# Projection weights for shared K/V and Q re-tiled from 256-column halves to per-k chunks of 512 columns in a twelve-slot ring

A Trainium2 kernel in raw Bass, reviewed for correctness before it was run.

## The reference

~~~python
import jax
import jax.numpy as jnp
from jax import lax
D_MODEL = 1024
BATCH = 1
SEQ = 1024
DEPTH = 2
DEC_BATCH = 8
DEC_SEQ = 1
PAST_LEN = 1024
PAGE_SIZE = 128
N_POOL_LAYERS = DEPTH // 2
N_ATTN_LAYERS = DEPTH - N_POOL_LAYERS
POOL_WINDOWS = (2, 4, 8, 16)
POOL_GROUP_W = D_MODEL // len(POOL_WINDOWS)
POOL_HIST = max(POOL_WINDOWS) - 1
D_FF = 2816
CONV_W = 3
ATTN_GROUPS = ((128, 1), (512, 4), (2048, 16))
N_GROUPS = len(ATTN_GROUPS)
HEADS_PER_GROUP = 8
HEAD_DIM = 64
ROT_DIM = HEAD_DIM // 4
ROPE_THETA = 500000.0
ATTN_BLOCK = 128
NORM_EPS = 1e-6
NEG_INF = -1e30
kernel_name = "yoco_pool_dilated_decoder_step"
def rms_norm(x, g):
    xf = x.astype(jnp.float32)
    y = xf * lax.rsqrt(jnp.mean(xf * xf, axis=-1, keepdims=True) + NORM_EPS)
    return (y * g.astype(jnp.float32)).astype(x.dtype)
def rotary(x, pos):
    inv_freq = ROPE_THETA ** (-jnp.arange(0, ROT_DIM, 2, dtype=jnp.float32) / ROT_DIM)
    ang = pos.astype(jnp.float32)[:, None] * inv_freq[None, :]
    shape = (1, pos.shape[0]) + (1,) * (x.ndim - 3) + (ROT_DIM // 2,)
    cos = jnp.cos(ang).reshape(shape)
    sin = jnp.sin(ang).reshape(shape)
    xf = x.astype(jnp.float32)
    x1 = xf[..., : ROT_DIM // 2]
    x2 = xf[..., ROT_DIM // 2: ROT_DIM]
    out = jnp.concatenate([x1 * cos - x2 * sin, x2 * cos + x1 * sin, xf[..., ROT_DIM:]], axis=-1)
    return out.astype(x.dtype)
def pool_mixer(ext, n_hist, pos, w_pool, scale):
    B, L, D = ext.shape
    T = L - n_hist
    ef = ext.astype(jnp.float32)
    csum = jnp.concatenate([jnp.zeros((B, 1, D), jnp.float32), jnp.cumsum(ef, axis=1)], axis=1)
    hi = csum[:, n_hist + 1:]
    cur = ef[:, n_hist:]
    t_end = jnp.arange(T) + n_hist + 1
    parts = []
    for g, w in enumerate(POOL_WINDOWS):
        sl = slice(g * POOL_GROUP_W, (g + 1) * POOL_GROUP_W)
        lo = jnp.take(csum[..., sl], jnp.maximum(t_end - w, 0), axis=1)
        cnt = jnp.minimum(pos + 1, w).astype(jnp.float32)[None, :, None]
        parts.append((hi[..., sl] - lo) / cnt - cur[..., sl])
    d = jnp.stack(parts, axis=2)
    mixed = jnp.einsum('btgc,gce->btge', d, w_pool.astype(jnp.float32)).reshape(B, T, D)
    return (mixed * scale.astype(jnp.float32)).astype(ext.dtype)
def conv_ffn(x, hist, g, w_up, cw, cb, w_down):
    h = rms_norm(x, g)
    u = jnp.einsum('btd,df->btf', h, w_up)
    ext = jnp.concatenate([hist.astype(u.dtype), u], axis=1)
    T = u.shape[1]
    c = cb + sum(cw[j] * ext[:, j: j + T] for j in range(CONV_W))
    a, b = jnp.split(c, 2, axis=-1)
    out = jnp.einsum('btf,fd->btd', jax.nn.silu(a) * b, w_down)
    return out, ext[:, -(CONV_W - 1):]
def shared_kv(x, pos, g_kv, w_kv, k_gain):
    B, T, _ = x.shape
    kv = jnp.einsum('btd,de->bte', rms_norm(x, g_kv), w_kv)
    kv = kv.reshape(B, T, 2, N_GROUPS, HEADS_PER_GROUP, HEAD_DIM)
    k = rotary(rms_norm(kv[:, :, 0], k_gain), pos)
    return k, kv[:, :, 1]
def project_q(x, pos, g, w_q, q_gain):
    B, T, _ = x.shape
    q = jnp.einsum('btd,de->bte', rms_norm(x, g), w_q)
    q = q.reshape(B, T, N_GROUPS, HEADS_PER_GROUP, HEAD_DIM)
    return rotary(rms_norm(q, q_gain), pos) * (HEAD_DIM ** -0.5)
def dilated_prompt(q, k, v, dil, n_back):
    B, S, H, E = q.shape
    L = S // dil
    nb = -(-L // ATTN_BLOCK)
    Lp = nb * ATTN_BLOCK
    def blocks(a):
        a = a.reshape(B, L, dil, H, E)
        a = jnp.pad(a, ((0, 0), (0, Lp - L), (0, 0), (0, 0), (0, 0)))
        return a.reshape(B, nb, ATTN_BLOCK, dil, H, E)
    def with_prev(a):
        prev = jnp.concatenate([jnp.zeros_like(a[:, :1]), a[:, :-1]], axis=1)
        return jnp.concatenate([prev, a], axis=2)
    qb = blocks(q)
    kk = with_prev(blocks(k))
    vv = with_prev(blocks(v))
    s = jnp.einsum('bnqrhe,bnkrhe->bnrhqk', qb, kk).astype(jnp.float32)
    qi = jnp.arange(ATTN_BLOCK)[:, None] + ATTN_BLOCK
    ki = jnp.arange(2 * ATTN_BLOCK)[None, :]
    dist = qi - ki
    key_idx = jnp.arange(nb)[:, None, None] * ATTN_BLOCK - ATTN_BLOCK + ki[None]
    mask = ((dist >= 0) & (dist <= n_back))[None] & (key_idx >= 0)
    s = jnp.where(mask[None, :, None, None], s, NEG_INF)
    lse = jax.nn.logsumexp(s, axis=-1)
    p = jnp.exp(s - lse[..., None])
    o = jnp.einsum('bnrhqk,bnkrhe->bnqrhe', p, vv.astype(jnp.float32))
    o = o.reshape(B, Lp, dil, H, E)[:, :L].reshape(B, S, H, E)
    lse = jnp.transpose(lse, (0, 1, 4, 2, 3)).reshape(B, Lp, dil, H)[:, :L].reshape(B, S, H)
    return o, lse
def dilated_sample(q, k_buf, v_buf, k_new, v_new, dil, n_back):
    n_buf = k_buf.shape[1]
    T = q.shape[1]
    kext = jnp.concatenate([k_buf.astype(k_new.dtype), k_new], axis=1)
    vext = jnp.concatenate([v_buf.astype(v_new.dtype), v_new], axis=1)
    idx = n_buf + jnp.arange(T)[:, None] - dil * jnp.arange(n_back + 1)[None, :]
    valid = idx >= 0
    idx = jnp.maximum(idx, 0)
    kg = jnp.take(kext, idx, axis=1)
    vg = jnp.take(vext, idx, axis=1)
    s = jnp.einsum('bthe,btkhe->bthk', q, kg).astype(jnp.float32)
    s = jnp.where(valid[None, :, None, :], s, NEG_INF)
    lse = jax.nn.logsumexp(s, axis=-1)
    p = jnp.exp(s - lse[..., None])
    o = jnp.einsum('bthk,btkhe->bthe', p, vg.astype(jnp.float32))
    return o, lse
def dilated_mixer(q, k, v, kv_hist, w_o):
    B, T = q.shape[:2]
    outs, lses = [], []
    for g, (win, dil) in enumerate(ATTN_GROUPS):
        n_back = win // dil
        if kv_hist is None:
            o, lse = dilated_prompt(q[:, :, g], k[:, :, g], v[:, :, g], dil, n_back)
        else:
            buf = kv_hist[g]
            o, lse = dilated_sample(q[:, :, g], buf[:, :, 0], buf[:, :, 1], k[:, :, g], v[:, :, g], dil, n_back)
        outs.append(o)
        lses.append(lse)
    wts = jax.nn.softmax(jnp.stack(lses, axis=0), axis=0)
    o = jnp.sum(wts[..., None] * jnp.stack(outs, axis=0), axis=0)
    return jnp.einsum('bte,ed->btd', o.reshape(B, T, HEADS_PER_GROUP * HEAD_DIM).astype(q.dtype), w_o)
def trunk(x, pos, pool_hist, conv_hist, kv_hist, g_pool, w_pool, pool_scale, g_ffn, w_up, conv_w,
          conv_b, w_down, g_kv, w_kv, k_gain, g_attn, w_q, q_gain, w_o):
    B, T, _ = x.shape
    new_pool, new_conv = [], []
    k_sh = v_sh = None
    for layer in range(DEPTH):
        if layer < N_POOL_LAYERS:
            xn = rms_norm(x, g_pool[layer])
            if pool_hist is None:
                ext, n_hist = xn, 0
            else:
                ext = jnp.concatenate([pool_hist[layer].astype(xn.dtype), xn], axis=1)
                n_hist = pool_hist.shape[2]
            x = x + pool_mixer(ext, n_hist, pos, w_pool[layer], pool_scale[layer])
            new_pool.append(ext[:, -POOL_HIST:])
        else:
            if layer == N_POOL_LAYERS:
                k_sh, v_sh = shared_kv(x, pos, g_kv, w_kv, k_gain)
            j = layer - N_POOL_LAYERS
            q = project_q(x, pos, g_attn[j], w_q[j], q_gain[j])
            x = x + dilated_mixer(q, k_sh, v_sh, kv_hist, w_o[j])
        if conv_hist is None:
            hist = jnp.zeros((B, CONV_W - 1, 2 * D_FF), x.dtype)
        else:
            hist = conv_hist[layer]
        f_out, h_new = conv_ffn(x, hist, g_ffn[layer], w_up[layer], conv_w[layer], conv_b[layer], w_down[layer])
        x = x + f_out
        new_conv.append(h_new)
    kv_new = []
    for g, (win, _) in enumerate(ATTN_GROUPS):
        rows = jnp.stack([k_sh[:, :, g], v_sh[:, :, g]], axis=2)
        kv_new.append(rows[:, -min(win, T):] if kv_hist is None else rows)
    return x, jnp.stack(new_pool, axis=0), jnp.stack(new_conv, axis=0), kv_new
def setup_inputs(seed: int = 0) -> dict:
    key = jax.random.key(seed)
    ks = jax.random.split(key, 22)
    f32 = jnp.float32
    def nrm(k, shape, s):
        return jax.random.normal(k, shape, f32) * s
    qkv_w = N_GROUPS * HEADS_PER_GROUP * HEAD_DIM
    out_w = HEADS_PER_GROUP * HEAD_DIM
    kv_shape = lambda win: (DEC_BATCH, min(win, PAST_LEN), 2, HEADS_PER_GROUP, HEAD_DIM)
    return {
        'x_prompt': nrm(ks[0], (BATCH, SEQ, D_MODEL), 1.0),
        'x_sample': nrm(ks[1], (DEC_BATCH, DEC_SEQ, D_MODEL), 1.0),
        'state_pool': nrm(ks[2], (N_POOL_LAYERS, DEC_BATCH, POOL_HIST, D_MODEL), 1.0),
        'state_conv': nrm(ks[3], (DEPTH, DEC_BATCH, CONV_W - 1, 2 * D_FF), 1.0),
        'cache_kv_w128': nrm(ks[4], kv_shape(ATTN_GROUPS[0][0]), 1.0),
        'cache_kv_w512': nrm(ks[5], kv_shape(ATTN_GROUPS[1][0]), 1.0),
        'cache_kv_w2048': nrm(ks[6], kv_shape(ATTN_GROUPS[2][0]), 1.0),
        'g_pool': 1.0 + nrm(ks[7], (N_POOL_LAYERS, D_MODEL), 0.05),
        'w_pool': nrm(ks[8], (N_POOL_LAYERS, len(POOL_WINDOWS), POOL_GROUP_W, POOL_GROUP_W), POOL_GROUP_W ** -0.5),
        'pool_scale': 1.0 + nrm(ks[9], (N_POOL_LAYERS, D_MODEL), 0.05),
        'g_ffn': 1.0 + nrm(ks[10], (DEPTH, D_MODEL), 0.05),
        'w_up': nrm(ks[11], (DEPTH, D_MODEL, 2 * D_FF), D_MODEL ** -0.5),
        'conv_w': nrm(ks[12], (DEPTH, CONV_W, 2 * D_FF), CONV_W ** -0.5),
        'conv_b': nrm(ks[13], (DEPTH, 2 * D_FF), 0.01),
        'w_down': nrm(ks[14], (DEPTH, D_FF, D_MODEL), D_FF ** -0.5),
        'g_kv': 1.0 + nrm(ks[15], (D_MODEL,), 0.05),
        'w_kv': nrm(ks[16], (D_MODEL, 2 * qkv_w), D_MODEL ** -0.5),
        'k_gain': 1.0 + nrm(ks[17], (HEAD_DIM,), 0.05),
        'g_attn': 1.0 + nrm(ks[18], (N_ATTN_LAYERS, D_MODEL), 0.05),
        'w_q': nrm(ks[19], (N_ATTN_LAYERS, D_MODEL, qkv_w), D_MODEL ** -0.5),
        'q_gain': 1.0 + nrm(ks[20], (N_ATTN_LAYERS, HEAD_DIM), 0.05),
        'w_o': nrm(ks[21], (N_ATTN_LAYERS, out_w, D_MODEL), out_w ** -0.5),
    }
def reference(x_prompt, x_sample, state_pool, state_conv, cache_kv_w128, cache_kv_w512, cache_kv_w2048,
              g_pool, w_pool, pool_scale, g_ffn, w_up, conv_w, conv_b, w_down, g_kv, w_kv, k_gain,
              g_attn, w_q, q_gain, w_o):
    pos_p = jnp.arange(x_prompt.shape[1], dtype=jnp.int32)
    y_p, pool_p, conv_p, kv_p = trunk(x_prompt, pos_p, None, None, None, g_pool, w_pool, pool_scale,
                                      g_ffn, w_up, conv_w, conv_b, w_down, g_kv, w_kv, k_gain,
                                      g_attn, w_q, q_gain, w_o)
    pos_s = PAST_LEN + jnp.arange(x_sample.shape[1], dtype=jnp.int32)
    y_s, pool_s, conv_s, kv_s = trunk(x_sample, pos_s, state_pool, state_conv,
                                      (cache_kv_w128, cache_kv_w512, cache_kv_w2048),
                                      g_pool, w_pool, pool_scale, g_ffn, w_up, conv_w, conv_b, w_down,
                                      g_kv, w_kv, k_gain, g_attn, w_q, q_gain, w_o)
    return (y_p, y_s, pool_p, pool_s, conv_p, conv_s, kv_p[0], kv_s[0], kv_p[1], kv_s[1], kv_p[2], kv_s[2])
_drawn_inputs = setup_inputs
def setup_inputs(seed=0):
    import zlib
    import numpy as np
    out = dict(_drawn_inputs(seed))
    spreads = {}
    factors = {'conv_b': 6.611, 'g_attn': 8.0, 'q_gain': 8.0}
    for name, (base, spread) in spreads.items():
        noise = np.random.default_rng([zlib.crc32(name.encode()), seed]).standard_normal(out[name].shape)
        drawn = base * np.exp(spread * noise) if base else spread * noise
        out[name] = jnp.asarray(drawn.astype(out[name].dtype))
    for name, factor in factors.items():
        out[name] = (out[name] * factor).astype(out[name].dtype)
    return out
~~~

## The kernel before

This version passed the check below.

Parts that the change does not touch are left out, as marked.

~~~python
from contextlib import ExitStack
import numpy as np
import concourse.bass as bass
import concourse.mybir as mybir
P = 128
D = 1024
T = 1024
NS = 8
N = T + NS
NC = 3
NW = N // NC
HN = N // 2
HB = HN // 2
KH = D // P // 2
KC = D // P
F = 2816
NF = F // P
DW = 384
DEPTH = 2
HIST = 15
TAIL = HIST + NS
CT = 2 + NS
BW = 144
WINDOWS = (2, 4, 8, 16)
GROUPS = 3
HEADS = 8
HD = 64
QW = HEADS * HD
DIL = (1, 4, 16)
HW = QW // 2
OW = QW + 2 * HEADS
SK = 129 + 129 + 65
XS = 32 + NS
EPS = 1e-6
NEG = -1e30
# ... lines 36 to 38 left out
ALU = mybir.AluOpType
ACT = mybir.ActivationFunctionType
AX = mybir.AxisListType
G_POOL, G_SCALE, G_FFN, G_KV, G_ATTN = 0, KC, 2 * KC, 4 * KC, 5 * KC
def build(nc, a, o):
    with ExitStack() as ctx:
        def sem(name):
            return ctx.enter_context(nc.semaphore(name))
        def sb(name, shape, dt=F32, scope=ctx):
            return scope.enter_context(nc.sbuf_tensor(name, shape, dt))
        ps = ctx.enter_context(nc.psum_tensor("ps", [P, 8, 512], F32))
# ... lines 50 to 153 left out
        dxh, dxl = (tuple(t[:, i, :] for t in (a_, b) for i in range(4)) for a_, b in ((gdh, bxh), (gdl, bxl)))
        r2 = ExitStack()
        blocks.update({b: (sb("h" + b, [P, KH, HN], F32R, r2), sb("l" + b, [P, KH, HN], F32R, r2)) for b in ("T3", "B22", "T4")})
        w31 = sb("w31", [P, 2, 1024], F32R, r2)
        wa = sb("wa", [P, 2, 512], F32R, r2)
        rn_ = ExitStack()
        w0x = sb("w0x", [P, 2, 512], F32R, rn_)
        rn_.close()
        rn_ = ExitStack()
        gn = sb("gn", [P, HN], F32, rn_)
        rn_.close()
        sb("over_w0x", [P, 2, 512], F32, r2)
        s0 = sb("s0", [P, 512], F32, r2)
        r2.close()
        r2 = ExitStack()
        sb("over_w", [P, 6, 1024], F32, r2)
        xin = sb("xin", [P, 8, D], F32, r2)
        band = sb("band", [P, 2, 4, BW], F32, r2)
        xsin = sb("xsin", [NS, D], F32, r2)
        r2.close()
        r2 = ExitStack()
        wp1h = sb("wp1h", [P, KC, HW], F32R, r2)
        wp1l = sb("wp1l", [P, KC, HW], F32R, r2)
        sb("over_w1", [P, 2048], F32, r2)
        wp0h = sb("wp0h", [P, KC, HW], F32R, r2)
        wp0l = sb("wp0l", [P, KC, HW], F32R, r2)
        sb("over_u", [P, 36], F32, r2)
        wp2h = sb("wp2h", [P, KC, HW], F32R, r2)
        wp2l = sb("wp2l", [P, KC, HW], F32R, r2)
        sb("over_g", [P, 32], F32, r2)
        kn = sb("kn", [P, 3, QW], F32, r2)
        rot = sb("rot", [P, 2, 9, 16], F32, r2)
        hg = sb("hg", [P, 2, HD], F32, r2)
        hs = sb("hs", [P, 5, HEADS], F32, r2)
        r2.close()
        wph, wpl = (wp0h, wp1h, wp2h), (wp0l, wp1l, wp2l)
        r2 = ExitStack()
        sb("over_wp1", [P, 2 * KC, HW], F32, r2)
        mask = sb("mask", [P, 3, QW], BF16, r2)
        identb = sb("identb", [P, P], BF16, r2)
        maskf = sb("maskf", [P, 3, P], F32, r2)
        qt0 = sb("qt0", [P, QW], F32, r2)
        r2.close()
        kvt0 = rb[:, 0:2 * QW]
        r2 = ExitStack()
        oTh = sb("oTh", [P, 4, N], F32R, r2)
        oTl = sb("oTl", [P, 4, N], F32R, r2)
        r2b = ExitStack()
        qb = sb("qb", [P, 2, GROUPS, QW], F32, r2b)
        kc = sb("kc", [P, 3, QW], F32, r2b)
        vc = sb("vc", [P, GROUPS, QW], F32, r2b)
        prod = sb("prod", [P, 1, QW], F32, r2b)
        r2b.close()
        woh = sb("woh", [P, 4, D], F32R, r2)
        wol = sb("wol", [P, 4, D], F32R, r2)
        r2.close()
        sq_flat = sq[:, :, :].rearrange("p s n -> p (s n)")
# ... lines 211 to 227 left out
        kvs = nc.dram_tensor("kvs", [GROUPS, N, 2, QW], F32, kind="Internal").ap()
        qs = nc.dram_tensor("qs", [GROUPS, N, QW], F32, kind="Internal").ap()
        gs = nc.dram_tensor("gs", [DEPTH, NF, P, N], F32, kind="Internal").ap()
        gneg = nc.dram_tensor("gneg", [DEPTH, NF, P, HN], F32, kind="Internal").ap()
        tsum = nc.dram_tensor("tsum", [DEPTH, 4, NF // 2, P, HN], F32, kind="Internal").ap()
        wsum = nc.dram_tensor("wsum", [DEPTH, 4, F // 2, 512], F32, kind="Internal").ap()
        xsp = nc.dram_tensor("xsp", [KC, P, N], F32, kind="Internal").ap()
        os_ = nc.dram_tensor("os_", [GROUPS, T, OW], F32, kind="Internal").ap()
# ... lines 236 to 262 left out
        PRODUCTS = ("P1", "P6", "P7", "P4", "P5", "P3", "P2")
        NP = NF // 2
        NSTEPS = 7 * NP
        FRESH = (0, 4, 6)
        TARGETS = ((0, 1), (0, 0), (1, 0), (1, 1), (1, 0), (0, 0), (0, 1))
        QUADS = {3: 0, 4: 1, 5: 2, 6: 3}
        RESULT_AT = {3: 0, 5: 1, 6: 2}
# ... lines 270 to 347 left out
        block = ctx.enter_context(nc.Block())
        def wait(e, s, v):
            if not isinstance(v, int) or v > 0:
                e.wait_ge(s, v)
# ... lines 352 to 365 left out
        XORDER = ([d for d in range(KC)], [d // 2 + KH * (d % 2) for d in range(KC)])
        T2_B21 = [(b, j) for b in ("T2", "B21") for j in range(KH)]
        PAIRS = [(b, j) for j in range(KH) for b in ("B11", "T1", "B21", "T2")]
        SPLITS = [e + [(b, j) for b in ("T3", "B22", "T4") for j in range(KH)] for e in (
            [("B11", 0)] + [(b, j) for i in range(1, KH) for b, j in (("B11", i), ("T1", i - 1))] + [("T1", KH - 1)] + T2_B21,
            PAIRS)]
        SUMS = [e + [(t, j) for t in (3, 4) for j in range(KH)] for e in (
# ... lines 373 to 392 left out
        def act_square(act, L, i, d):
            S = split[2 * L]
# ... lines 395 to 407 left out
        def act_high(act, L, b, k):
# ... lines 409 to 414 left out
            if b == "B22":
                act.wait_ge(xb_m, KH * L + k + 1)
            nc.scalar.activation(blocks[b][0][:, k, :], src, ACT.Copy, scale=scale).then_inc(xb_h, 1)
        def act_scaled(act, L, k):
            act.wait_ge(*spilled(L, KH + k))
            act.wait_ge(split_sq, split[2 * L].sq + XORDER[L].index(KH + k) + 1)
            r = half(x[:, KH + k, :], 1)
            nc.scalar.activation(r, r, ACT.Copy, scale=xgain(L, KH + k)).then_inc(xb_m, 1)
        def dve_low(v, L, b, k):
            src, scale = {"B11": (half(x[:, k, :], 0), xgain(L, k)), "T1": (half(x[:, k, :], 0), xgain(L, k)),
# ... lines 425 to 429 left out
            nc.vector.scalar_tensor_tensor(out=lo, in0=src, scalar=scale, in1=hi.bitcast(F32), op0=ALU.mult,
                                           op1=ALU.subtract).then_inc(xb_l, 1)
        def dve_sum(v, L, t, k):
            l0, r0 = half(x[:, k, :], 0), half(x[:, k, :], 1)
# ... lines 434 to 444 left out
            else:
                v.wait_ge(*high_done(L, "T2", k))
                ins = nc.vector.scalar_tensor_tensor(out=l1, in0=l1, scalar=xgain(L, KH + k), in1=l0, op0=ALU.mult,
                                                     op1=ALU.subtract)
            ins.then_inc(xb_t, 1)
        def pool_split(g, S):
            for d in range(1, KC - 2):
# ... lines 452 to 455 left out
        CH = 16
# ... lines 457 to 539 left out
        def dve_start(v):
# ... lines 541 to 567 left out
            v.wait_ge(wp_h, 1)
            nc.vector.tensor_tensor(wl[:, 1:3, :], stage[:, 1:3, :], wh[:, 1:3, :].bitcast(F32), ALU.subtract).then_inc(wp_l, 1)
            def low(c):
                v.wait_ge(bd, c + 1)
                v.wait_ge(dif_h, c + 1)
                b = band_bank(c)
                nc.vector.scalar_tensor_tensor(
                    out=dl[:, c % 4, 0:T].rearrange("p (b n) -> p b n", b=2), in0=ps[:, b:b + 2, :],
                    scalar=gT[:, G_POOL + c:G_POOL + c + 1],
                    in1=dh[:, c % 4, 0:T].bitcast(F32).rearrange("p (b n) -> p b n", b=2), op0=ALU.mult,
                    op1=ALU.subtract).then_inc(dif_l, 1)
            def low_samples(c):
                v.wait_ge(ds_h, c + 1)
                nc.vector.tensor_tensor(dl[:, c % 4, T:N], hsum[:, c, :], dh[:, c % 4, T:N].bitcast(F32),
                                        ALU.subtract).then_inc(ds_l, 1)
            def samples():
                v.wait_ge(ds_pe, 1)
# ... lines 585 to 805 left out
        AH, AL = slice(0, 512), slice(512, 1024)
# ... lines 807 to 925 left out
        def dve_blocks(v, L):
            S = ffn[L]
# ... lines 928 to 1004 left out
        def act_blocks(act, S, Sx):
            L = S.L
# ... lines 1007 to 1189 left out
        TAILS = {(NF - 3, 0): (0, 1), (NF - 3, 1): (2, 3), (NF - 2, 0): (6, 7), (NF - 2, 1): (8, 9), (NF - 1, 0): (4,),
                 (NF, 0): (5, 10)}
        TAIL_ORDER = [q for some in TAILS.values() for q in some]
# ... lines 1193 to 1203 left out
        def act_conv_tails(act, L, S, some):
            for q in some:
# ... lines 1206 to 1211 left out
                cols = slice(q * 512, (q + 1) * 512)
                act.dma_start(o["conv_prompt"][L, 0][:, cols], ctm[0:2, i % 2, :]).then_inc(ct_out[i % 2], 16)
                act.dma_start(o["conv_sample"][L, :, 1, cols], ctm[2:CT, i % 2, :]).then_inc(ct_out[i % 2], 16)
        def dve_w_s31(v, S, f):
            for i in range(2):
# ... lines 1217 to 1225 left out
        def dve_c22(v, S, f):
# ... lines 1227 to 1230 left out
            nc.vector.scalar_tensor_tensor(out=cols2(ub[:, 2 + HN:2 + N]), in0=bank2(4), scalar=-1.0, in1=cols2(half(acc, 1)),
                                           op0=ALU.mult, op1=ALU.subtract).then_inc(f_cs, 1)
        def dve_c12(v, S, f):
            v.wait_ge(f_pr, product_done(S, f, "P3"))
# ... lines 1235 to 1260 left out
        def dve_ffn(v, L, S):
            def body(f, last):
                dve_norm(v, S, ua, 0, f - 1)
                dve_low_w(v, w24[:, 1, :], sq[:, 1, 0:1024], w24[:, 0, :], (f_hi, weights(S, f, "s24")), f_lo)
# ... lines 1265 to 1298 left out
        def dve_down(v, S, n):
# ... lines 1300 to 1304 left out
            v.wait_ge(f_dh, S.dh + 2 * n + 1)
            nc.vector.tensor_tensor(dwl[slot], dwr[slot], dwh[slot].bitcast(F32), ALU.subtract).then_inc(f_dl, 1)
            v.wait_ge(f_dh, S.dh + 2 * n + 2)
            if i == 1:
                ins = nc.vector.scalar_tensor_tensor(out=dxl[slot], in0=dxr[slot], scalar=-1.0, in1=dxh[slot].bitcast(F32),
                                                     op0=ALU.mult, op1=ALU.subtract)
            else:
                ins = nc.vector.tensor_tensor(dxl[slot], dxr[slot], dxh[slot].bitcast(F32), ALU.subtract)
            ins.then_inc(f_dl, 1)
        def act_down(act, S, n):
            i, slot = n // NP, slot_of(n)
            act.wait_ge(f_wd_in[n % 4], S.wd_in[n % 4] + 32 * (n // 4) + 32)
            act.wait_ge(*((f_pr, product_done(S, NF - 1, "P5" if n < 4 else "P4")) if n < 8 else step_done(S, n - 4)))
            nc.scalar.activation(dwh[slot], dwr[slot], ACT.Copy).then_inc(f_dh, 1)
            nc.scalar.activation(dxh[slot], dxr[slot], ACT.Copy, scale=-1.0 if i == 1 else 1.0).then_inc(f_dh, 1)
        def add_x(v, S, i, d):
            v.wait_ge(f_fin, S.fin + KH * i + d + 1)
            if i < 4:
                v.wait_ge(x_in, 16 * KC * 2 * S.L + 16 * KH * (i + 1))
            t = quadrant(x, i, d)
            nc.vector.tensor_tensor(cols2(t), cols2(t), bank2(2 * d), ALU.subtract if i in (2, 3, 4) else ALU.add).then_inc(f_xa, 1)
        SUM_ROUNDS = NF + 5
        W_ROUND = (0, 1, 3, 4, 6, 7, 9, 10, 12, 13, 15)
        W_LAGS = {0: 2, 1: 2, 2: 1, 3: 1, 4: 1, 5: 1}
        T_LAGS = {0: 2, 1: 1, NP: 2, NP + 1: 1, NP + 4: 1, NP + 5: 1}
# ... lines 1330 to 1389 left out
        def act_split_quad(act, S, Sx, i, d):
# ... lines 1391 to 1397 left out
            nc.scalar.activation(half(to, TARGETS[i][1]), quadrant(x, i, d), ACT.Square).then_inc(split_sq, 1)
            nc.scalar.activation(quadrant(xh, i, d), quadrant(x, i, d), ACT.Copy).then_inc(split_hi, 1)
        def added(j):
            return j + 1 - (1 if j < 4 else 2)
        def dve_split_quad(v, S, Sx, i, d):
            v.wait_ge(split_hi, Sx.hi + KH * QUADS[i] + d + 1)
            nc.vector.tensor_tensor(quadrant(xl, i, d), quadrant(x, i, d), quadrant(xh, i, d).bitcast(F32),
                                    ALU.subtract).then_inc(split_lo, 1)
        def pool_quads(g, Sx):
            for i in (3, 4, 5, 6):
# ... lines 1408 to 1448 left out
        def act_ffn(act, L, S):
            def tap(f, h):
# ... lines 1451 to 1455 left out
                nc.scalar.activation(c[:, :], u[:, 2:2 + N], ACT.Identity,
                                     bias=cbT[:, bass.ds(f + (L * 2 * NF + h * NF), 1)],
                                     scale=cwT[:, bass.ds(f + ((L * 3 + 2) * 2 * NF + h * NF), 1)]).then_inc(f_tap, 1)
                nc.scalar.activation(utail[:, bass.ds(f + h * NF, 1), :].rearrange("p o c -> p (o c)"), u[:, T:2 + N],
                                     ACT.Copy).then_inc(f_ut, 1)
# ... lines 1461 to 1463 left out
            def negated(f, h):
                act.wait_ge(f_prod, f + (S.prod + 1))
                nc.scalar.activation(gn[:, :], half(cb, h), ACT.Copy, scale=-1.0).then_inc(f_silu_ng, 1)
            def body(f, last, tails, h=1):
                act_copy_c21(act, S, f - 1)
                act_copy_e1(act, S, f)
# ... lines 1470 to 1507 left out
        RESULTS = ([[(1, (5, 6, 7))]], [[(1, (0, 1, 2, 3))], [(0, (0, 1, 2, 3))]], [[(0, (4, 5, 6, 7))], [(1, (4,))]])
# ... lines 1509 to 1534 left out
            e.wait_ge(wo_y_pe, KC + KH * r + d + 1)
            for dst, src in result_copies(r, d):
                if d % 2:
                    nc.vector.tensor_copy(dst, src).then_inc(y_v, 1)
                else:
                    nc.scalar.activation(dst, src, ACT.Copy).then_inc(y_a, 1)
        STORES = sum(2 * (len(p) + (r != 1)) for r, p in enumerate(RESULTS))
        def store_result(e, r, d):
            for i in (d - 1, d):
                result_copied(e, r, i)
            for parts in RESULTS[r]:
                for D1, tiles in parts:
                    cols = slice((KH * D1 + d - 1) * P, (KH * D1 + d + 1) * P)
                    e.dma_start(o["y_prompt"][0][tiles[0] * P:(tiles[-1] + 1) * P, cols].rearrange("(i p) n -> p i n", p=P),
                                yst[:, tiles[0]:tiles[-1] + 1, cols]).then_inc(y_out, 16)
            if r != 1:
                D1 = 1 if r == 0 else 0
                cols = slice((KH * D1 + d - 1) * P, (KH * D1 + d + 1) * P)
                e.dma_start(o["y_sample"][:, 0, cols], yst[0:NS, 8, cols]).then_inc(y_out, 16)
        MT = [P] * 8 + [NS]
        K0 = 5
        def pj_src(u, half, part, g, later):
            cols = slice(half * HW, (half + 1) * HW)
            if u == 1:
                w = a["w_q"][0].rearrange("(k p) (g n) -> g p k n", p=P, g=GROUPS)
            else:
                w = a["w_kv"].rearrange("(k p) (c g n) -> c g p k n", p=P, c=2, g=GROUPS)[u // 2]
            return w[later:][bass.ds(g, 1), :, 4 * part:4 * part + 4, cols].rearrange("o p k n -> p (o k) n")
        def sp_project(sp):
            S = ffn[0]
            def load(m, g, free=False):
                src = pj_src(m % 12 // 4, m % 4 // 2, m % 2, g, m // 12)
                if m >= 3 and not free:
                    sp.wait_ge(pj_l, 12 * g + (m - 2))
                sp.dma_start(stage[:, m % 3, :].rearrange("p (k n) -> p k n", k=4), src).then_inc(piece_in[m % 3], 16)
            def body(g, last):
                for u in range(3):
                    for t in range(9):
                        G = 27 * g + 9 * u + t
                        M = MT[t]
                        if u == 0 and t == 5:
                            sp.wait_ge(pj_l, 12 * g + 6)
                        if u == 2:
                            sp.wait_ge(pj_v, G + (K0 + 1))
                        else:
                            sp.wait_ge(pj_r, 5 * (18 * g + (9 if u else 0) + t + 1))
                        rows = slice(t * P, t * P + M)
                        dst = qs[bass.ds(g, 1), rows, :] if u == 1 else kvs[bass.ds(g, 1), rows, u // 2, :]
                        sp.dma_start(dst.rearrange("o p n -> (o p) n"), kn[0:M, t % 3, :]).then_inc(rows_out[t % 3], 16)
                        if last and u == 2 and t == 3:
                            sp_first_tiles(sp)
                        for m in {2: [4 * u + 7], 5: [4 * u + 8], 8: [4 * u + 9, 4 * u + 10]}.get(t, []):
                            if m < 12 or not last:
                                load(m, g, free=(m == 8))
            for m, n in ((1, NSTEPS - 1), (0, NSTEPS), (2, NSTEPS)):
                sp.wait_ge(f_dl, S.dl + 2 * n)
                load(m, 0)
            load(3, 0)
            sp.wait_ge(f_fin, S.fin + 7 * KH)
            sp.dma_start(rot[:, :, :, :], a["rot"]).then_inc(rows_out[0], 16)
            sp.dma_start(hg[:, 0, :], a["k_gain"].partition_broadcast(P)).then_inc(rows_out[1], 16)
            sp.dma_start(hg[:, 1, :], a["q_gain"][0].partition_broadcast(P)).then_inc(rows_out[2], 16)
            for m in range(4, 7):
                load(m, 0)
            with sp.Fori(0, GROUPS - 1) as g:
                body(g, False)
            body(GROUPS - 1, True)
        def first_pieces(e, act):
            S = ffn[0]
            e.wait_ge(f_kept, S.kept + 32 * NF)
            for m in range(4):
                pj_piece(e, 0, m, act)
        def pj_piece(e, g, m, act):
            u, H, part = m % 12 // 4, m // 2, m % 2
            gain = G_ATTN if u == 1 else G_KV
            if act:
                e.wait_ge(piece_in[m % 3], 64 * g + 16 * (m // 3 + 1))
                if H % 2:
                    wait(e, pj_half, 3 * g + (H - 1) // 2)
                else:
                    wait(e, pj_pe, 27 * g + (9 * ((H - 3) // 2 + 1) + 1))
            else:
                e.wait_ge(pj_h, 12 * g + m + 1)
            for i in range(4):
                k = 4 * part + i
                w = stage[:, m % 3, i * HW:(i + 1) * HW]
                sc_ = gT[:, gain + k:gain + k + 1]
                if act:
                    ins = nc.scalar.activation(wph[H % 3][:, k, :], w, ACT.Copy, scale=sc_)
                else:
                    ins = nc.vector.scalar_tensor_tensor(out=wpl[H % 3][:, k, :], in0=w, scalar=sc_,
                                                         in1=wph[H % 3][:, k, :].bitcast(F32), op0=ALU.mult, op1=ALU.subtract)
            ins.then_inc(pj_h if act else pj_l, 1)
        def pieces_at(u, t, last):
            if u == 2 and last:
                return []
            return {3: [4 * u + 4], 5: [4 * u + 5], 7: [4 * u + 6, 4 * u + 7]}.get(t, [])
        def act_project(act):
            act.wait_ge(f_fin, 7 * KH)
            act.wait_ge(pj_v, 1)
            act.wait_ge(pj_s, 1)
            nc.scalar.activation(rtok[:, :], rtmp[:, 0, :], ACT.Sqrt).then_inc(pj_a, 1)
            def sample_low(g, u):
                act.wait_ge(pj_v, 27 * g + 9 * u + K0 + 8)
                nc.scalar.activation(srow, ps[32:XS, 2, :], ACT.Copy).then_inc(pj_k, 1)
            def body(g, last):
                for u in range(3):
                    for t in range(9):
                        for m in pieces_at(u, t, last):
                            pj_piece(act, g, m, True)
                        M, G = MT[t], 27 * g + 9 * u + t
                        if u != 2:
                            Q = 18 * g + (9 if u else 0) + t
                            act.wait_ge(pj_pe, G + 1)
                            act.wait_ge(pj_v, K0)
                            act.wait_ge(pj_s, 7 * Q + 1)
                            if t == 8:
                                sample_low(g, u)
                                act.wait_ge(pj_k, 6 * g + 2 * u + 2)
                            nc.scalar.activation(sq[0:M, 0, 0:QW], srow if t == 8 else ps[0:M, t % 3, :], ACT.Square,
                                                 scale=rtok[0:M, t:t + 1]).then_inc(pj_sq, 1)
                            act.wait_ge(pj_s, 7 * Q + 3)
                            nc.scalar.activation(hs[0:M, 2, :], hs[0:M, 1, :], ACT.Sqrt).then_inc(pj_rt, 1)
                        elif t == 8:
                            act.wait_ge(pj_pe, G + 1)
                            sample_low(g, u)
            with act.Fori(0, GROUPS - 1) as g:
                body(g, False)
            body(GROUPS - 1, True)
        def dve_project(v):
# ... lines 1665 to 1667 left out
            newton(v, rtmp[:, 0, :], rtok[:, :], rtmp[:, 2, :], pj_v, 1, pj_a, 1)
            nc.vector.memset(xs[:, :, :].bitcast(F32), 0.0).then_inc(pj_x, 1)
            v.wait_ge(pj_x, 1)
            v.wait_ge(split_hi, split[1].hi + 4 * KH)
            nc.vector.tensor_copy(xs[:, :, 0:NS], xh[:, :, T:N].bitcast(F32)).then_inc(pj_x, 1)
            v.wait_ge(split_lo, split[1].lo + 4 * KH)
            nc.vector.tensor_copy(xs[:, :, 32:XS], xl[:, :, T:N].bitcast(F32)).then_inc(pj_x, 1)
            def sample_sum(g, u):
                v.wait_ge(pj_k, 6 * g + 2 * u + 1)
                nc.vector.tensor_tensor(srow, srow, ps[0:NS, 2, :], ALU.add).then_inc(pj_k, 1)
                v.wait_ge(pj_k, 6 * g + 2 * u + 2)
            def body(g, last):
                for u in range(3):
                    for t in range(9):
# ... lines 1682 to 1685 left out
                        M, G = MT[t], 27 * g + 9 * u + t
# ... lines 1687 to 1691 left out
                        if u == 2:
                            v.wait_ge(pj_pe, G + 1)
                            nc.vector.tensor_scalar(kn[0:M, b, :], row, rtok[0:M, t:t + 1], None,
                                                    ALU.mult).then_inc(pj_v, 1)
                        else:
                            Q = 18 * g + (9 if u else 0) + t
# ... lines 1698 to 1713 left out
        def dve_masks(v):
            v.wait_ge(in_mask, 16)
            nc.vector.tensor_copy(identb[:, :], ident[:, :]).then_inc(at_mk, 1)
            for m in range(3):
# ... lines 1718 to 1720 left out
                else:
                    ins = nc.vector.tensor_copy(mask[:, m, 0:2 * P].rearrange("p (w n) -> p w n", w=2),
                                                maskf[:, m, :].unsqueeze(1).to_broadcast([P, 2, P]))
                ins.then_inc(at_mk, 1)
        def pool_project(q):
            for i in range(3):
                q.wait_ge(rows_out[i], 16)
            half = HEADS * 8
            with q.Fori(0, GROUPS) as g:
                for u in (0, 1):
                    for t in range(9):
                        M, G, b = MT[t], 27 * g + 9 * u + t, t % 3
                        n = 5 * (18 * g + (9 if u else 0) + t)
                        row = kn[0:M, b, :].rearrange("p (h e) -> p h e", h=HEADS)
                        t1 = sq[0:M, 1, 0:2 * half].rearrange("p (h e) -> p h e", h=HEADS)
                        t2 = sq[0:M, 1, 2 * half:4 * half].rearrange("p (h e) -> p h e", h=HEADS)
                        def per_head(tab, w):
                            return tab.unsqueeze(1).to_broadcast([M, HEADS, w])
                        q.wait_ge(pj_v, G + (K0 + 1))
                        nc.gpsimd.tensor_tensor(row, row, per_head(hg[0:M, 1 if u else 0, :], HD), ALU.mult).then_inc(pj_r, 1)
                        q.wait_ge(pj_r, n + 1)
                        nc.gpsimd.tensor_tensor(t1, row[:, :, 0:16], per_head(rot[0:M, 0, t, :], 16), ALU.mult).then_inc(pj_r, 1)
                        nc.gpsimd.tensor_tensor(t2[:, :, 0:8], row[:, :, 8:16], per_head(rot[0:M, 1, t, 0:8], 8),
                                                ALU.mult).then_inc(pj_r, 1)
                        nc.gpsimd.tensor_tensor(t2[:, :, 8:16], row[:, :, 0:8], per_head(rot[0:M, 1, t, 8:16], 8),
                                                ALU.mult).then_inc(pj_r, 1)
                        q.wait_ge(pj_r, n + 4)
                        nc.gpsimd.tensor_tensor(row[:, :, 0:16], t1, t2, ALU.add).then_inc(pj_r, 1)
        def pe_project(pe):
            order = [(t, h) for t in range(7) for h in range(2)] + [(7, 0), (8, 0), (7, 1), (8, 1)]
            def body(g, first):
                for u in range(3):
                    for t, h in order:
                        start = first and u == 0
                        M, G, tok = MT[t], 27 * g + 9 * u + t, slice(t * P, t * P + MT[t])
                        if h == 0 and not (start and t < 3):
                            pe.wait_ge(pj_v, G + (K0 - 2))
                        W, Wt = wph[(2 * u + h) % 3], wpl[(2 * u + h) % 3]
                        for k in range(KC):
                            if t == 0 and k % 4 == 0:
                                pe.wait_ge(pj_l, 12 * g + 4 * u + 2 * h + k // 4 + 1)
                            if start and h == 0 and k == 0:
                                pe.wait_ge(split_lo, split[1].lo + KH * (3 if t < 4 else 4))
                                pe.wait_ge(f_xa, 6 * KH + (1, 1, 2)[t % 3])
                            if t == 8:
                                out = ps[0:XS, 2, h * HW:(h + 1) * HW]
                                pe.wait_ge(pj_x, 3)
                                pe.matmul(out, xs[:, k, :], W[:, k, :], start=(k == 0), stop=False)
                                mm = pe.matmul(out, xs[:, k, :], Wt[:, k, :], start=False, stop=(k == KC - 1))
                                continue
                            out = ps[0:M, t % 3, h * HW:(h + 1) * HW]
                            pe.matmul(out, xh[:, k, tok], W[:, k, :], start=(k == 0), stop=False)
                            pe.matmul(out, xh[:, k, tok], Wt[:, k, :], start=False, stop=False)
                            mm = pe.matmul(out, xl[:, k, tok], W[:, k, :], start=False, stop=(k == KC - 1))
                        if h == 1:
                            mm.then_inc(pj_pe, 1)
                        elif t == 8:
                            mm.then_inc(pj_half, 1)
                        if start and t == 0 and h == 1:
                            pe.wait_ge(split_acc, split[1].acc + 2 * KC - 2)
                            pe.wait_ge(f_xa, 7 * KH)
                            for i in range(9):
                                mm = pe.matmul(ps[0:MT[i], 7, i:i + 1], acc[:, i * P:i * P + MT[i]], ones[:, 0:1],
                                               start=True, stop=True)
                            mm.then_inc(pj_n, 1)
            body(0, True)
            with pe.Fori(1, GROUPS) as g:
                body(g, False)
        STEPS = [(0, n, 0, n > 0) for n in range(8)] + [(1, n, r, n > 0) for r in range(4) for n in range(2)] + \
            [(2, s, 0, False) for s in range(8)]
        ROWS = 16 + 16 * 9 * GROUPS
        NSTEP, NH = len(STEPS), 2 * len(STEPS)
        def tile_rows(src, s):
            g, n, r, _ = STEPS[s]
            if g == 0:
                return [(slice(0, P), src[n * P:(n + 1) * P, :])]
            if g == 1:
                return [(slice(0, P), src.rearrange("(m r) c -> r m c", r=4)[r, n * P:(n + 1) * P, :])]
            v = src.rearrange("(u r) c -> r u c", r=16)
            return [(slice(64 * e, 64 * e + 64), v[2 * n + e]) for e in range(2)]
# ... lines 1801 to 1810 left out
        KEYS = (P, P, 64)
        CACHES = ("cache_kv_w128", "cache_kv_w512", "cache_kv_w2048")
        ST = 3 * NS
        H_SC, H_NEW, H_SM = 3, 28, 33
        WIN = (128, 512, T)
        KV_PARTS = [(g, r, min(P, N - r), name) for g, name in enumerate(("kv_w128", "kv_w512", "kv_w2048"))
# ... lines 1817 to 1827 left out
        def sp_attention(sp):
            sp.wait_ge(pj_pe, 27 * GROUPS)
            def load_q(s):
                if s >= 2:
                    sp.wait_ge(at_tp, 2 * s - 3)
                for part, src in tile_rows(qs[STEPS[s][0], 0:T], s):
                    sp.dma_start(qt[part, s % 2, :], src).then_inc(at_q[s % 2], 16)
            def load_kv(s):
                if s >= 4:
                    sp.wait_ge(at_o, 2 * s - 4 if STEPS[s - 3][3] else 2 * s - 6)
                for part, src in tile_rows(kvs[STEPS[s][0], 0:T].rearrange("t c n -> t (c n)"), s):
                    sp.dma_start(kvt[part, s % 4, :], src).then_inc(at_kv[s % 4], 16)
            def load_sample(n):
                s, g = n // 3, n % 3
# ... lines 1842 to 1851 left out
            sp.wait_ge(pj_h, 12 * GROUPS)
            sp.wait_ge(pj_l, 12 * GROUPS)
            for i in range(3):
                sp.wait_ge(rows_out[i], ROWS)
# ... lines 1856 to 1893 left out
        def store_o(e, s):
            e.wait_ge(at_oc, 2 * s + 2)
            e.wait_ge(at_e, 2 * s + 2)
            for part, dst in tile_rows(os_[STEPS[s][0]], s):
                e.dma_start(dst, osb[part, s % 3, :]).then_inc(rows_out[s % 3], 16)
        def scores_out(i):
            b = 2 * (i % 2)
            return ps[:, b:b + 2, 0:2 * span(i)].rearrange("p b (h n) -> p b h n", h=2)
        def pe_attention(pe):
# ... lines 1903 to 1906 left out
            def turn_q(s):
                pe.wait_ge(at_q[s % 2], moved(s, 2))
                wait(pe, at_tc, 2 * s)
                turn(q_tile(s), s)
            def turn_k(s):
# ... lines 1912 to 1938 left out
            def turn_p(i):
                pe.wait_ge(at_e, i + 1)
                if i:
                    pe.wait_ge(at_pa, i)
                wait(pe, at_pb, wides(i - 1))
                for n in range(8 if wide(i) else 4):
                    mm = pe.transpose(ps[:, 4 + n // 4, n % 4 * P:(n % 4 + 1) * P], prob[:, i % 2, n * P:(n + 1) * P],
                                      ident[:, :])
                mm.then_inc(at_pt, 1)
            def outputs(i):
                s = i // 2
                pe.wait_ge(at_pa, i + 1)
                wait(pe, at_pb, wides(i))
                if i:
                    pe.wait_ge(at_oc, i)
# ... lines 1954 to 2067 left out
        def dve_new_keys(v):
# ... lines 2069 to 2071 left out
            for g in range(GROUPS):
                wait(v, sm_new, 2 * g)
                nc.vector.tensor_tensor(tmp, qn[:, g, :], stage[0:NS, g, 0:QW], ALU.mult).then_inc(sm_new, 1)
                v.wait_ge(sm_new, 2 * g + 1)
# ... lines 2076 to 2083 left out
        def dve_sample_probs(v):
            v.wait_ge(sm_pe, 3)
            v.wait_ge(sm_z, 1)
            for part, g0, g1 in ((P, 0, 2), (64, 2, 3)):
                nc.vector.tensor_copy(pT[0:part, g0 * 256:g1 * 256].rearrange("p (s w) -> p s w", w=32)[:, :, 0:HEADS],
                                      ps[0:part, 5, g0 * 64:g1 * 64].rearrange("p (s w) -> p s w", w=HEADS)).then_inc(sm_st, 1)
            nc.vector.tensor_copy(pnew, ps[0:NS, 5, 448:472]).then_inc(sm_st, 1)
            v.wait_ge(sm_st, 7)
            def part(dst, g):
                nc.vector.tensor_tensor(dst.rearrange("p (h e) -> p h e", h=HEADS),
                                        stage[0:NS, g, QW:2 * QW].rearrange("p (h e) -> p h e", h=HEADS),
# ... lines 2095 to 2103 left out
        def act_attention(act):
            for i in range(NH + 2):
                if i < NH:
# ... lines 2107 to 2111 left out
                    for j in range(4):
                        h = 4 * (i % 2) + j
                        ins = nc.scalar.activation(prob[:, i % 2, j * n:(j + 1) * n], src[:, j % 2, j // 2, :], ACT.Exp,
                                                   bias=osb[:, s % 3, QW + h:QW + h + 1],
                                                   accum_out=osb[:, s % 3, QW + HEADS + h:QW + HEADS + h + 1])
                    ins.then_inc(at_e, 1)
                if 0 < i <= NH and wide(i - 1):
                    act.wait_ge(at_pt, i)
# ... lines 2120 to 2124 left out
        def pool_attention(q):
# ... lines 2126 to 2128 left out
            for n in range(ST):
# ... lines 2130 to 2132 left out
                q.wait_ge(sm_k[n % 3], 16 * (n // 3 + 1))
                wait(q, sm_r, n)
                nc.gpsimd.tensor_tensor(prod[0:KEYS[g], 0, :], kc[0:KEYS[g], n % 3, :], qb[0:KEYS[g], s % 2, g, :],
                                        ALU.mult).then_inc(sm_p, 1)
        MG = 7
        def turn_bank(t):
            return (6, 7, 4)[t % 3]
        def sp_merge(sp):
# ... lines 2141 to 2148 left out
            def load_wo(k):
                if k == 0:
                    sp.wait_ge(sm_st, 12)
                if k == 3:
                    sp.wait_ge(wo_h, 1)
                    sp.wait_ge(wo_l, 1)
                sp.dma_start(stage[:, k % 3, :], a["w_o"][0, k * P:(k + 1) * P, :]).then_inc(piece_in[k % 3], 16)
            for t in range(8):
                load(t)
                if 2 <= t < 6:
                    load_wo(t - 2)
        def dve_merge(v):
            def first(t):
# ... lines 2162 to 2169 left out
                nc.vector.tensor_tensor(ow[:, b, 1, :].rearrange("p (g h) -> p g h", g=GROUPS),
                                        ow[:, b, 0, 0:8].unsqueeze(1).to_broadcast([P, GROUPS, HEADS]), nm,
                                        ALU.subtract).then_inc(mg_a, 1)
            def weighted(dst, src, w, h=HEADS):
                return dict(out=dst.rearrange("p (h e) -> p h e", h=h), in0=src.rearrange("p (h e) -> p h e", h=h),
                            in1=w.unsqueeze(2).to_broadcast([P, h, HD]), op=ALU.mult)
            def second(t):
# ... lines 2177 to 2198 left out
                nc.vector.tensor_tensor(ot[:, b, 0, :], ot[:, b, 0, :], ot[:, b, 1, :], ALU.add).then_inc(mg_v, 1)
            def lo(t):
                v.wait_ge(mg_h, t + 1)
                nc.vector.tensor_tensor(oTl[:, :, t * P:(t + 1) * P], ps[:, turn_bank(t), :].rearrange("p (c n) -> p c n", c=4),
                                        oTh[:, :, t * P:(t + 1) * P].bitcast(F32), ALU.subtract).then_inc(mg_l, 1)
            def split_wo(k):
                v.wait_ge(wo_h, k + 1)
# ... lines 2206 to 2444 left out
_OUTS = {
# ... lines 2446 to 2451 left out
def kernel(**inputs):
# ... lines 2453 to 2456 left out
    a = {name[3:]: nc.dram_tensor(name, v.shape, mybir.dt.from_np(v.dtype), kind="ExternalInput").ap()
         for name, v in arrays.items()}
    o = {name: nc.dram_tensor("out_" + name, shape, F32, kind="ExternalOutput").ap() for name, shape in _OUTS.items()}
# ... lines 2460 to 2463 left out
~~~

## The change

The K, Q and V projections previously ran each token tile as two 256-column halves, with three weight buffers that each held a half for all eight k blocks. The change keeps weights as twelve ring slots, one k block wide, each holding the high and low part of 512 columns. One matmul then fills a whole PSUM bank, and the matmul count falls by half. Slots are released one k block at a time during the sample tile, through seven `pj_half` increments per projection, so pieces for the next projection can be split while the current one finishes.

~~~diff
--- before.py
+++ after.py
@@ -171,23 +171,20 @@
         band = sb("band", [P, 2, 4, BW], F32, r2)
         xsin = sb("xsin", [NS, D], F32, r2)
         r2.close()
         r2 = ExitStack()
-        wp1h = sb("wp1h", [P, KC, HW], F32R, r2)
-        wp1l = sb("wp1l", [P, KC, HW], F32R, r2)
+        wq0 = sb("wq0", [P, 4, 2, QW], F32R, r2)
         sb("over_w1", [P, 2048], F32, r2)
-        wp0h = sb("wp0h", [P, KC, HW], F32R, r2)
-        wp0l = sb("wp0l", [P, KC, HW], F32R, r2)
+        wq1 = sb("wq1", [P, 4, 2, QW], F32R, r2)
         sb("over_u", [P, 36], F32, r2)
-        wp2h = sb("wp2h", [P, KC, HW], F32R, r2)
-        wp2l = sb("wp2l", [P, KC, HW], F32R, r2)
+        wq2 = sb("wq2", [P, 4, 2, QW], F32R, r2)
         sb("over_g", [P, 32], F32, r2)
         kn = sb("kn", [P, 3, QW], F32, r2)
         rot = sb("rot", [P, 2, 9, 16], F32, r2)
         hg = sb("hg", [P, 2, HD], F32, r2)
         hs = sb("hs", [P, 5, HEADS], F32, r2)
         r2.close()
-        wph, wpl = (wp0h, wp1h, wp2h), (wp0l, wp1l, wp2l)
+        wq = [t[:, i] for t in (wq0, wq1, wq2) for i in range(4)]
         r2 = ExitStack()
         sb("over_wp1", [P, 2 * KC, HW], F32, r2)
         mask = sb("mask", [P, 3, QW], BF16, r2)
         identb = sb("identb", [P, P], BF16, r2)
@@ -1552,22 +1549,21 @@
                 cols = slice((KH * D1 + d - 1) * P, (KH * D1 + d + 1) * P)
                 e.dma_start(o["y_sample"][:, 0, cols], yst[0:NS, 8, cols]).then_inc(y_out, 16)
         MT = [P] * 8 + [NS]
         K0 = 5
-        def pj_src(u, half, part, g, later):
-            cols = slice(half * HW, (half + 1) * HW)
+        def pj_src(u, part, g, later):
             if u == 1:
                 w = a["w_q"][0].rearrange("(k p) (g n) -> g p k n", p=P, g=GROUPS)
             else:
                 w = a["w_kv"].rearrange("(k p) (c g n) -> c g p k n", p=P, c=2, g=GROUPS)[u // 2]
-            return w[later:][bass.ds(g, 1), :, 4 * part:4 * part + 4, cols].rearrange("o p k n -> p (o k) n")
+            return w[later:][bass.ds(g, 1), :, 2 * part:2 * part + 2, :].rearrange("o p k n -> p (o k) n")
         def sp_project(sp):
             S = ffn[0]
             def load(m, g, free=False):
-                src = pj_src(m % 12 // 4, m % 4 // 2, m % 2, g, m // 12)
+                src = pj_src(m % 12 // 4, m % 4, g, m // 12)
                 if m >= 3 and not free:
                     sp.wait_ge(pj_l, 12 * g + (m - 2))
-                sp.dma_start(stage[:, m % 3, :].rearrange("p (k n) -> p k n", k=4), src).then_inc(piece_in[m % 3], 16)
+                sp.dma_start(stage[:, m % 3, :].rearrange("p (k n) -> p k n", k=2), src).then_inc(piece_in[m % 3], 16)
             def body(g, last):
                 for u in range(3):
                     for t in range(9):
                         G = 27 * g + 9 * u + t
@@ -1604,32 +1600,34 @@
             e.wait_ge(f_kept, S.kept + 32 * NF)
             for m in range(4):
                 pj_piece(e, 0, m, act)
         def pj_piece(e, g, m, act):
-            u, H, part = m % 12 // 4, m // 2, m % 2
+            u, part = m % 12 // 4, m % 4
             gain = G_ATTN if u == 1 else G_KV
             if act:
                 e.wait_ge(piece_in[m % 3], 64 * g + 16 * (m // 3 + 1))
-                if H % 2:
-                    wait(e, pj_half, 3 * g + (H - 1) // 2)
-                else:
-                    wait(e, pj_pe, 27 * g + (9 * ((H - 3) // 2 + 1) + 1))
             else:
                 e.wait_ge(pj_h, 12 * g + m + 1)
-            for i in range(4):
-                k = 4 * part + i
-                w = stage[:, m % 3, i * HW:(i + 1) * HW]
+            for i in range(2):
+                k, n = 2 * part + i, 2 * m + i
+                if act and m in (4, 5):
+                    e.wait_ge(pj_pe, 27 * g + 1)
+                elif act and m >= 6:
+                    U, last = (n - 12) // KC, (n - 12) % KC
+                    e.wait_ge(*((pj_pe, 27 * g + 9 * (U + 1)) if last == KC - 1 else (pj_half, 21 * g + (7 * U + last + 1))))
+                w = stage[:, m % 3, i * QW:(i + 1) * QW]
                 sc_ = gT[:, gain + k:gain + k + 1]
+                hi, lo = wq[n % 12][:, 0, :], wq[n % 12][:, 1, :]
                 if act:
-                    ins = nc.scalar.activation(wph[H % 3][:, k, :], w, ACT.Copy, scale=sc_)
+                    ins = nc.scalar.activation(hi, w, ACT.Copy, scale=sc_)
                 else:
-                    ins = nc.vector.scalar_tensor_tensor(out=wpl[H % 3][:, k, :], in0=w, scalar=sc_,
-                                                         in1=wph[H % 3][:, k, :].bitcast(F32), op0=ALU.mult, op1=ALU.subtract)
+                    ins = nc.vector.scalar_tensor_tensor(out=lo, in0=w, scalar=sc_, in1=hi.bitcast(F32), op0=ALU.mult,
+                                                         op1=ALU.subtract)
             ins.then_inc(pj_h if act else pj_l, 1)
         def pieces_at(u, t, last):
             if u == 2 and last:
                 return []
-            return {3: [4 * u + 4], 5: [4 * u + 5], 7: [4 * u + 6, 4 * u + 7]}.get(t, [])
+            return {3: [4 * u + 4], 5: [4 * u + 5], 8: [4 * u + 6, 4 * u + 7]}.get(t, [])
         def act_project(act):
             act.wait_ge(f_fin, 7 * KH)
             act.wait_ge(pj_v, 1)
             act.wait_ge(pj_s, 1)
@@ -1746,38 +1744,36 @@
                                                 ALU.mult).then_inc(pj_r, 1)
                         q.wait_ge(pj_r, n + 4)
                         nc.gpsimd.tensor_tensor(row[:, :, 0:16], t1, t2, ALU.add).then_inc(pj_r, 1)
         def pe_project(pe):
-            order = [(t, h) for t in range(7) for h in range(2)] + [(7, 0), (8, 0), (7, 1), (8, 1)]
             def body(g, first):
                 for u in range(3):
-                    for t, h in order:
+                    for t in range(9):
                         start = first and u == 0
                         M, G, tok = MT[t], 27 * g + 9 * u + t, slice(t * P, t * P + MT[t])
-                        if h == 0 and not (start and t < 3):
+                        if not (start and t < 3):
                             pe.wait_ge(pj_v, G + (K0 - 2))
-                        W, Wt = wph[(2 * u + h) % 3], wpl[(2 * u + h) % 3]
                         for k in range(KC):
-                            if t == 0 and k % 4 == 0:
-                                pe.wait_ge(pj_l, 12 * g + 4 * u + 2 * h + k // 4 + 1)
-                            if start and h == 0 and k == 0:
+                            W, Wt = (wq[(8 * u + k) % 12][:, i, :] for i in range(2))
+                            if t == 0 and k % 2 == 0:
+                                pe.wait_ge(pj_l, 12 * g + 4 * u + k // 2 + 1)
+                            if start and k == 0:
                                 pe.wait_ge(split_lo, split[1].lo + KH * (3 if t < 4 else 4))
                                 pe.wait_ge(f_xa, 6 * KH + (1, 1, 2)[t % 3])
                             if t == 8:
-                                out = ps[0:XS, 2, h * HW:(h + 1) * HW]
+                                out = ps[0:XS, 2, :]
                                 pe.wait_ge(pj_x, 3)
-                                pe.matmul(out, xs[:, k, :], W[:, k, :], start=(k == 0), stop=False)
-                                mm = pe.matmul(out, xs[:, k, :], Wt[:, k, :], start=False, stop=(k == KC - 1))
+                                pe.matmul(out, xs[:, k, :], W, start=(k == 0), stop=False)
+                                mm = pe.matmul(out, xs[:, k, :], Wt, start=False, stop=(k == KC - 1))
+                                if k < KC - 1:
+                                    mm.then_inc(pj_half, 1)
                                 continue
-                            out = ps[0:M, t % 3, h * HW:(h + 1) * HW]
-                            pe.matmul(out, xh[:, k, tok], W[:, k, :], start=(k == 0), stop=False)
-                            pe.matmul(out, xh[:, k, tok], Wt[:, k, :], start=False, stop=False)
-                            mm = pe.matmul(out, xl[:, k, tok], W[:, k, :], start=False, stop=(k == KC - 1))
-                        if h == 1:
-                            mm.then_inc(pj_pe, 1)
-                        elif t == 8:
-                            mm.then_inc(pj_half, 1)
-                        if start and t == 0 and h == 1:
+                            out = ps[0:M, t % 3, :]
+                            pe.matmul(out, xh[:, k, tok], W, start=(k == 0), stop=False)
+                            pe.matmul(out, xh[:, k, tok], Wt, start=False, stop=False)
+                            mm = pe.matmul(out, xl[:, k, tok], W, start=False, stop=(k == KC - 1))
+                        mm.then_inc(pj_pe, 1)
+                        if start and t == 0:
                             pe.wait_ge(split_acc, split[1].acc + 2 * KC - 2)
                             pe.wait_ge(f_xa, 7 * KH)
                             for i in range(9):
                                 mm = pe.matmul(ps[0:MT[i], 7, i:i + 1], acc[:, i * P:i * P + MT[i]], ones[:, 0:1],
~~~

## The check

The check is the build for the chip, then a run in the instruction-level simulator with its race detector on. The run must end, and the outputs must be finite and agree with the reference within bounds. The ways it can end:

A. it passes
B. a data race: two accesses to the same memory (SBUF, PSUM or DRAM) that nothing orders, a PSUM bank conflict among them
C. a semaphore race: a wait that different increments can meet, or an increment or clear that is not ordered with a wait and can change what the wait sees
D. deadlock or hang: instructions wait on each other for ever, whether the build finds the cycle, the simulator stops, or the run times out
E. NaN or inf turns up in an output or on the way
F. wrong values: finite, but they differ from the reference by more than the check allows
G. a read of memory that was never written or still holds another tile's data, or an access out of bounds
H. the build refuses the kernel: no space, an operand or instruction that the hardware rules do not allow, or a check of the builder such as low-precision accumulation
I. the chip stops the program with an error

## The review, before the run

**Space and overlays.** Each `wq` tensor is 4·2·512 = 4096 floats, the same as the old high and low pair. The three regions therefore start at 0, 6144 and 10280 as before, and `kn`, `rot` and the mask layout do not move. Mask, `identb`, `maskf` and `qt0` end at 5824, inside the unused gap 4096–6144.

**First pieces.** Pieces 0..3 fill slots 0..7, which is the same union of regions as before, but `wq0` now comes first. ACT's high parts now reach offsets 2048–4096, which only VectorE wrote before, and do so without the `pj_l` wait behind piece 3's load. The order that holds is `f_kept` plus `piece_in[0]`, whose load follows `f_dl` at `S.dl + 2 * NSTEPS`. This is enough unless the last down-projection operands live there. The separate `f_fin` wait after `load(3, 0)` suggests the pieces were already meant to overlap those last steps, but the hidden layout does not prove it.

**Slot reuse.** Chunk n = 2m+i uses slot n%12, and PE reads `(8 * u + k) % 12`. A group has 24 chunks, so the mapping repeats in each group.
- Pieces 4 and 5 (slots 8..11) replace the previous group's u=2, k=4..7. They wait `27*g + 1`, after that group has ended.
- From m=6 the old occupant is n−12. For m=6, n=12,13 wait for `pj_half` 21g+1 and 21g+2.
- m=9, n=19 waits for `pj_pe` 27g+9, the end of u=0.
- m=12, n=24 gives U=1, last=4 and waits for 21g+12. m=15, n=31 waits for 21g+18.

PE increments `pj_half` for k=0..6 at t=8, seven per u and 21 per group. k=7 increments `pj_pe`, still 27 per group. The increment is on the `Wt` matmul, the second read of the slot. VectorE's low write follows `pj_h`, so it is ordered behind ACT's wait.

**Piece counts.** `pj_h` and `pj_l` still rise once per piece, on i=1. PE's wait `12*g + 4*u + k//2 + 1` names exactly piece 4u+k//2. Stage slot m%3 is reloaded after `pj_l` reaches 12g+m−2, which is piece m−3 finished. `piece_in` remains 64 per group and slot.

**Deadlock at t=8.** ACT's pieces 4u+6 and 4u+7 wait for PE t=8, k=0..3. PE t=8 needs `pj_v` ≥ G+3, tile 5 finished, which ACT and VectorE have passed. It does not need those pieces. VectorE's low part waits only for `pj_h`, and PE's next t=0 then waits for `pj_l`. SP loaded 4u+6 at the previous t=8 and 4u+7 at t=2. That t=2 load waits for VectorE's piece at t=3, which precedes any need for SP's later stores. No cycle. The last group drops its u=2 pieces, leaving 36 in all.

**PSUM.** A 512-column fp32 output is exactly one 2 KiB bank, which the Trainium skill's PSUM page allows. Banks rotate t%3, and PE waits for tile t−3 through `pj_v`. For samples, bank 2 is written by t=8, read by ACT at partitions 32–39 and VectorE at 0–7 after `pj_pe`, and reused at the next t=2 once t=8 is counted. The single `start` at k=0 covers the bank, and no second group is open.

**Shapes and numerics.** The source is [P,2,512] with `2 * part` up to 6, matching the stage view. Gain index k = 2·part+i is right. The three products and their k order are unchanged. `xs` is zeroed between its two parts.

**Least trust.** The overlays deserve the least trust. Besides the start, the region idle during the last group's u=2 was the middle one and is now the first. A hidden early attention write to the middle region would race. The visible early tiles use the gap and `rb`, and `sp_attention` begins with `sp.wait_ge(pj_pe, 27 * GROUPS)`.

Chances: A 86%, B 6%, C 1%, D 2%, E 0.5%, F 1.5%, G 1%, H 1.5%, I 0.5%.
Forecast: A.

## The result

The version passed the check. It also gave the right result on a Trainium2 chip.

## Why

The version passed the check and gave the right result on a Trainium2 chip. The printed code explains most of that by counting.

**Release of a weight slot.** Chunk `n = 2 * m + i` lands in slot `n % 12`, and PE reads `(8 * u + k) % 12`. A group has 24 chunks, two turns of the ring, so slot numbers are the same in every group. From piece 6 on, the previous occupant is chunk n−12, with `U, last = (n - 12) // KC, (n - 12) % KC`. Pieces 4u+6 and 4u+7 replace k=0..3 of the same u and wait for `pj_half` at 21g+7u+1 to 21g+7u+4. For u=0 and u=1, pieces 4u+8 and 4u+9 replace k=4..7. Their first three chunks wait for `pj_half`, and the last waits for `pj_pe` at 27g+9(u+1).

PE increments `pj_half` only where `if k < KC - 1` holds at t=8. That is seven per projection and 21 per group, which matches both factors in the wait. An increment at k=7 as well would give 24 per group, and later waits would be met too early (not run).

**Where the increment sits.** `mm` is the `Wt` matmul, the second reader of the slot. ACT writes the high part after the wait, and VectorE writes the low part after `pj_h`. With the increment on the `W` matmul, VectorE could overwrite the low part before PE had read it (not run).

**Pieces 4 and 5.** They wait for `27 * g + 1`. PE is in order, so the first tile of group g being done means the previous group's u=2, the former user of slots 8..11, is done. The old code gave its third buffer the same wait at pieces 4 and 5, so that memory is first written no earlier than before.

**The move to t=8.** Pieces 4u+6 and 4u+7 need PE's sample tile of the same u. PE at t=8 waits for `G + (K0 - 2)`, which is tile 5 finished. In ACT's code the pieces at t=8 come after the work of tiles 0 to 7, so ACT has already issued its part of tile 5. VectorE needs none of these pieces to finish tile 5, if its left-out calls follow `pieces_at` as ACT's do.

At t=5 the same pieces would precede ACT's square of tile 5. For u=0 and u=1, ACT would then wait for PE's t=8, and PE would wait for a tile that needs that square: a deadlock (not run). By the same counting t=7 would stall ACT, and VectorE behind `pj_h`, but would not close this cycle (not run).

**SP's loads at t=8.** `load` for 4u+9 and 4u+10 waits for `pj_l` at 12g+4u+7 and 12g+4u+8, that is, for pieces 4u+6 and 4u+7. In SP's code the tile 8 store precedes these loads, and the pieces use stage data loaded earlier. SP holds nothing they need.

**PSUM.** `ps[0:M, t % 3, :]` is 512 fp32, exactly one 2 KiB bank. One accumulation group now fills the bank where two halves did before. Apart from the first three tiles of the first projection, tile t waits for tile t−3 through `pj_v`. The sample tile reuses bank 2 after tile 5.

**Numerics.** The products per k, three for a prompt tile and two for the sample tile, and their order are unchanged. Only the column width of each matmul doubled.

**Not settled by the printed code.** High parts now reach offsets 2048–4096 of the first region at start-up, and in the last group's u=2 the idle region is the first, not the middle. Whether a left-out line uses those bytes at those times cannot be read here. The race detector's pass is the evidence that nothing collides. No timing is shown, so the gain from fewer matmuls is unknown.

## On a chip

The chip run gave the right result, so correctness there is shown for that run, though not how much time the wider matmuls save. The Trainium skill's PSUM page says bank collisions and accumulation mistakes can depend on overlap in time and on bits left by earlier kernels; here each bank's group opens with `start=(k == 0)` and after the first three tiles the bank rotation waits on `pj_v`, which rests on the code.

## The review in hindsight

The forecast was right. The step that decided it was the slot arithmetic: chunk n against n−12, seven `pj_half` per u and 21 per group, and the remark that "The increment is on the `Wt` matmul, the second read of the slot." That closed the main risk with numbers.

The deadlock paragraph has a small gap. It follows SP's load at t=2 but not the loads of 4u+9 and 4u+10 at t=8, which wait for the very pieces the change moved to t=8. `sp.wait_ge(pj_l, 12 * g + (m - 2))` shows this, and the order store, then load, in `sp_project` closes it.

It also says that tile 5 is one "which ACT and VectorE have passed". The code shows that for ACT. At u=2, where ACT has no row work before t=8, VectorE may lag, and what matters is that it can finish tile 5 without the moved pieces.

The doubt about the overlays was fair and was weighted low.

## What to carry to other kernels

When a buffer is cut into smaller ring slots with earlier release, recompute three numbers together: the slot of each chunk, its previous occupant, and the release count per loop trip. Check that the release sits on the last reader of the slot or, as for pieces 4 and 5 here, on a later compute instruction of the same in-order engine, or behind a wait or an explicit drain that covers that reader. When filling moves to a later tile, follow every engine that waits on the filled pieces, loaders included, and confirm that the work the releasing engine needs comes earlier in each waiter's code.
